# A change to a kernel

A Trainium2 kernel in raw Bass. Each change is traced through the code before it is run; then its result is given, and at the end why.

## The inputs

From the reference program:

~~~python
D_MODEL = 1024
BATCH = 1
SEQ = 2048
DEPTH = 1
D_MIX = D_MODEL
HG_HEADS = 4
HG_DK = 64
HG_DV = 64
HG_WIDTH = HG_HEADS * HG_DV
HG_CHUNK = 64
POOL_WINDOWS = (2, 4, 8, 16)
POOL_GROUPS = len(POOL_WINDOWS)
POOL_GDIM = 64
POOL_WIDTH = POOL_GROUPS * POOL_GDIM
ATT_HEADS = 8
ATT_KV_HEADS = 2
ATT_HDIM = 64
ATT_WIDTH = ATT_HEADS * ATT_HDIM
WINDOW = 128
ATT_BLOCK = WINDOW
D_FF = 2816
CONV_WIDTH = 3
EPS = 1e-6
IN_COLS = (HG_HEADS * HG_DK, HG_HEADS * HG_DK, HG_WIDTH, HG_WIDTH, POOL_WIDTH,
           ATT_WIDTH, ATT_KV_HEADS * ATT_HDIM, ATT_KV_HEADS * ATT_HDIM)
IN_SPLITS = tuple(int(s) for s in np.cumsum(IN_COLS)[:-1])
D_IN = sum(IN_COLS)
kernel_name = 'hymba_style_hybrid_block'
_drawn_inputs = setup_inputs
def setup_inputs(seed: int = 0) -> dict:
    key = jax.random.key(seed)
    ks = jax.random.split(key, 20)
    def nrm(k, shape, scale):
        return jax.random.normal(k, shape, jnp.float32) * scale
    return {
        'x': nrm(ks[0], (BATCH, SEQ, D_MODEL), 1.0),
        'c': nrm(ks[1], (BATCH, D_MODEL), 1.0),
        'w_ada': nrm(ks[2], (DEPTH, D_MODEL, 6 * D_MODEL), D_MODEL ** -0.5),
        'b_ada': nrm(ks[3], (DEPTH, 6 * D_MODEL), 0.01),
        'g_pre_mix': 1.0 + nrm(ks[4], (DEPTH, D_MODEL), 0.1),
        'g_post_mix': 1.0 + nrm(ks[5], (DEPTH, D_MODEL), 0.1),
        'w_in': nrm(ks[6], (DEPTH, D_MODEL, D_IN), D_MODEL ** -0.5),
        'hg_lb_logits': nrm(ks[7], (DEPTH, HG_HEADS * HG_DK), 1.0),
        'hg_norm': 1.0 + nrm(ks[8], (DEPTH, HG_DV), 0.1),
        'pool_w': nrm(ks[9], (DEPTH, POOL_GROUPS, POOL_GDIM, POOL_GDIM), POOL_GDIM ** -0.5),
        'pool_scale': 1.0 + nrm(ks[10], (DEPTH, POOL_WIDTH), 0.1),
        'attn_sinks': nrm(ks[11], (DEPTH, ATT_HEADS), 1.0),
        'w_out': nrm(ks[12], (DEPTH, D_MIX, D_MODEL), D_MIX ** -0.5),
        'g_pre_ffn': 1.0 + nrm(ks[13], (DEPTH, D_MODEL), 0.1),
        'g_post_ffn': 1.0 + nrm(ks[14], (DEPTH, D_MODEL), 0.1),
        'w_up': nrm(ks[15], (DEPTH, D_MODEL, 2 * D_FF), D_MODEL ** -0.5),
        'conv_w': nrm(ks[16], (DEPTH, CONV_WIDTH, 2 * D_FF), CONV_WIDTH ** -0.5),
        'conv_b': nrm(ks[17], (DEPTH, 2 * D_FF), 0.01),
        'w_down': nrm(ks[18], (DEPTH, D_FF, D_MODEL), D_FF ** -0.5),
    }
def setup_inputs(seed=0):
    import zlib
    import numpy as np
    out = dict(_drawn_inputs(seed))
    spreads = {}
    factors = {'b_ada': 3.644, 'attn_sinks': 8.0, 'conv_b': 8.0}
    for name, (base, spread) in spreads.items():
        noise = np.random.default_rng([zlib.crc32(name.encode()), seed]).standard_normal(out[name].shape)
        drawn = base * np.exp(spread * noise) if base else spread * noise
        out[name] = jnp.asarray(drawn.astype(out[name].dtype))
    for name, factor in factors.items():
        out[name] = (out[name] * factor).astype(out[name].dtype)
    return out
~~~

## The kernel

This version passes the check below. Parts that the changes do not touch are left out, as marked.

~~~python
import concourse.bass as bass
from concourse import mybir
from contextlib import ExitStack
P = 128
D = 1024
S = 2048
BT = 512
NB = S // BT
TT = BT // P
KD = D // P
DIN = 2048
FF = 2816
# ... lines 13 to 22 left out
UK = 8
RING = 4
IN_PAIRS = (2, 0, 4, 14, 6, 10, 12, 8)
U_IN, U_OUT = 16, 8
OFF_OUT = U_IN
# ... lines 28 to 30 left out
LG = NF - 1
ST0 = tuple(sum(NS[:f]) for f in range(NF))
# ... lines 33 to 44 left out
def sequence():
    up, down, n = {}, {}, U_IN + U_OUT
# ... lines 47 to 55 left out
UP_UNIT, DN_UNIT, UNITS = sequence()
assert UNITS % RING == 0
UP_OF = {n: key for key, n in UP_UNIT.items()}
DN_OF = {DN_UNIT[f] + q: (f, q) for f in range(LG) for q in range(7)}
def pair_of(n):
    if n in UP_OF:
        f, i, u = UP_OF[n]
        return (U_IN + U_OUT) // 2 + 2 * (ST0[f] + i) + u // 2, u % 2
    if n >= DN_UNIT[LG]:
        v = n - DN_UNIT[LG]
        return (U_IN + U_OUT) // 2 + 2 * STEPS + v // 2, v % 2
    return n // 2, n % 2
def width(n):
# ... lines 69 to 76 stand in the diff
        return name, b * (8 if q in COPIES else Y_ADDS) + (2 * of.index(q) + t + 1)
    return "y_added", b * Y_ADDS + (2 * len(ADDS) + (f - 1) * 14 + 2 * q + t + 1)
E_IN = U_IN
EVACS = E_IN + 4 * STEPS
# ... lines 81 to 100 left out
def hymba_block(nc, x, c, w_ada, b_ada, g_pre_mix, g_post_mix, w_in, hg_norm, pool_w, pool_scale,
# ... lines 102 to 115 left out
    split_w = nc.dram_tensor("split_w", [UNITS, P, 2, UK * P], fp32, kind="Internal").ap()
    ctx = ExitStack()
    with ctx:
        def sb(name, shape, dt=fp32, at=ctx):
            return at.enter_context(nc.sbuf_tensor(name, shape, dt))
        def sem(name):
# ... lines 122 to 133 stand in the diff
        xts.close()
        XT = sb("XT", [P, TT, D])
        T32 = sb("T32", [P, 2, BT])
# ... lines 137 to 146 left out
        AB = sb("AB", [P, 2, 2, KD])
        GC = sb("GC", [P, 2, KD])
        cact = sb("cact", [P, KD])
        CA = sb("CA", [P, KD, 32])
# ... lines 151 to 173 left out
        nrm = ExitStack()
        XN = sb("XN", [P, TT, D], fp32, nrm)
        nrm.close()
        mix = ExitStack()
        def mb(name, shape, dt=fp32):
            return sb(name, shape, dt, mix)
        GT = mb("GT", [P, TT, 256])
# ... lines 181 to 183 left out
        fst = ExitStack()
        F = sb("F", [P, 2, BT], fp32, fst)
        fst.close()
# ... lines 187 to 190 left out
        wide_a = ExitStack()
        AWA = sb("AWA", [P, 4, 512], fp32, wide_a)
        wide_a.close()
# ... lines 194 to 196 left out
        VH = mb("VH", [P, TT, 256])
# ... lines 198 to 201 left out
        early = ExitStack()
        UT = sb("UT", [P, 3, BT], fp32, early)
        KG = sb("KG", [P, 2, BT], fp32, early)
        ZB = sb("ZB", [P, 2, 2 * BT], fp32, early)
        wide = ExitStack()
        AWZ = sb("AWZ", [P, 4, 512], fp32, wide)
        wide.close()
        ZR = sb("ZR", [P, 2, 2 * TT, P // 2], fp32, early)
        early.close()
        late = ExitStack()
        SM = sb("SM", [P, 3, 4, WIN], fp32, late)
        PT = sb("PT", [P, 2, 2, 4, P], fp32, late)
        late.close()
        res = ExitStack()
        XR = sb("XR", [P, TT, D], fp32, res)
        res.close()
        mix.close()
        ffn = ExitStack()
# ... lines 220 to 229 left out
        ffn.close()
        pre = ExitStack()
# ... lines 232 to 239 left out
        pre.close()
        gk = ExitStack()
        AWG = sb("AWG", [P, 4, 512], fp32, gk)
        AWO = sb("AWO", [P, 4, 512], fp32, gk)
        gk.close()
# ... lines 245 to 250 left out
        ada_bank = lambda e: ADA_FIRST.index(e) if e < ADA_PRE else ADA_BANK
        ada_turn = lambda e: ADA_FIRST.index(e) if e < ADA_PRE else e
        unit_bank = lambda u, first: FILL_BANK if u >= 12 else u % ADA_BANK if first else u % RING
        ps = ctx.enter_context(nc.psum_tensor("ps", [P, 8, 512], fp32))
        names = """ada0 ada1 ada2 ada3 ada4 ada5 ada6 ada7 ada8 ada9 ada_taken ada_col ident_ready params2 mod_read ab_ready next_loaded next_sq next_r raw0 raw1 w_hi w_lo unit_done ada_mm params const_ready stage_tr stage_taken cact_ready dg_ready
          g_mm g_taken x_loaded out_stored prep_r xn_ready prep_tr t32_ready t32_hi xn_high y_read t32_split acc_taken softplus logk k_ready qk_ready
          b_ready q_softplus q_sub q_exp q_ready bexp qe_ready kdd kdexp kd_ready lev_sub lev_exp z_ready level_mm level_taken
          tok_tr tok_taken dstate_mm state_ready pool_ready pool_mm intra_mm hgo_mm hgo_taken oss_ready or_ready g_softplus g_sub g_exp o_squared o_ready hgt_tr
# ... lines 259 to 266 left out
        def split_place(n):
            hi, lo = (flat3(w(n % RING))[:, 0:width(n)] for w in (wh, wl))
            if n in DN_OF:
                return quarter(RAW_OF[DN_OF[n][1]]), hi, lo
            pair, half = pair_of(n)
# ... lines 272 to 276 left out
        def _(sp):
# ... lines 278 to 299 left out
            load(0, w_in_d[:, :, IN_PAIRS[0] * P:IN_PAIRS[0] * P + 256], KD)
            load_set(1)
            load_set(3)
            load(1, w_in_d[:, :, IN_PAIRS[1] * P:IN_PAIRS[1] * P + 256], KD)
            sp.wait_ge(s["w_lo"], 2)
            load(0, w_in_d[:, :, IN_PAIRS[2] * P:IN_PAIRS[2] * P + 256], KD)
# ... lines 306 to 315 left out
            def keep(n):
                src = slot_at(n % RING).rearrange("p a k n -> p a (k n)").bitcast(fp32)
                if width(n) == UK * P:
                    sp.dma_start(split_w[n], src).then_inc(s[f"kept{n % RING}"], 16)
                else:
                    sp.dma_start(split_w[n][:, :, 0:width(n)], src[:, :, 0:width(n)]).then_inc(s[f"kept{n % RING}"], 16)
            def fetch(b, n):
                slot = slot_of(b, n)
                if b == 1:
                    sp.wait_ge(s[f"kept{n % RING}"], 16 * (n // RING + 1))
                dst = slot_at(slot).rearrange("p a k n -> p a (k n)").bitcast(fp32)
                if width(n) == UK * P:
                    sp.dma_start(dst, split_w[n]).then_inc(s[f"pair{slot}"], 16)
                else:
                    sp.dma_start(dst[:, :, 0:width(n)], split_w[n][:, :, 0:width(n)]).then_inc(s[f"pair{slot}"], 16)
# ... lines 331 to 351 left out
            def first_block():
# ... lines 353 to 356 left out
                def load_pair(q, src):
                    free_raw(q)
                    load(q % 2, src, KD)
# ... lines 360 to 370 left out
                sp.wait_ge(s["prep_tr"], KD)
# ... lines 372 to 391 left out
                for q in range(U_OUT // 2):
                    load_half(OFF_OUT // 2 + q, w_out_d, 4 * ((q + 1) % 2), 4, q // 2)
                load_x(0)
                def load_up(k):
                    col = (k // 2) * 256 + (k % 2) * FF
                    load((OFF_OUT + U_OUT + 2 * k) // 2 % 2, w_up_d[:, :, col:col + 256], KD)
                for k in range(2):
                    free_raw((OFF_OUT + U_OUT) // 2 + k)
# ... lines 400 to 403 left out
                def load_last(p):
                    rows_ = 2 * ST0[LG] + 3 * (p % 2)
                    pair, _ = pair_of(DN_UNIT[LG] + 2 * p)
                    sp.dma_start(by512(flat3(raw[:, pair % 2, :, :])[:, 0:1536]),
                                 w_down_d[:, rows_:rows_ + 3, (p // 2) * 512:(p // 2) * 512 + 512]).then_inc(s[f"raw{pair % 2}"], 16)
                for n in range(OFF_OUT + U_OUT, UNITS):
# ... lines 410 to 425 left out
                for n in range(SLOTS):
                    if n < 2:
                        sp.wait_ge(s["w_lo"], UNITS)
                    else:
                        sp.wait_ge(s["unit_done"], UNITS + n - SLOTS + 1)
                        sp.wait_ge(s[f"kept{n - 2}"], 4 * UNITS)
                    fetch(1, n)
                store_out(0)
# ... lines 434 to 442 stand in the diff
                    refill(n)
                    if n == UP_UNIT[LG, 0, 2] and not last:
                        load_next(b)
                for u in range(0 if last else SLOTS):
                    sp.wait_ge(s["unit_done"], ub_ + (UNITS + u - SLOTS + 1))
# ... lines 448 to 455 left out
        def _(pool):
# ... lines 457 to 507 left out
            pool.wait_ge(s["w_lo"], RING)
            for n in range(RING, UNITS):
                pool.wait_ge(s["unit_done"], n - RING + 1)
# ... lines 511 to 533 left out
        def _(pe):
            mm, tr = nc.tensor.matmul, nc.tensor.transpose
# ... lines 536 to 541 left out
            def ada_rows(e):
                for h in range(2):
                    slot, use = ada_use(e, h)
                    pe.wait_ge(s[f"ada{slot}"], 16 * use)
                    for j in range(4):
                        ins = mm(ps[32 * j:32 * j + 32, ada_bank(e), :], CA[:, 4 * h + j, :], AW[slot][:, j, :],
                                 start=(h == 0), stop=(h == 1))
                ins.then_inc(s["ada_mm"], 1)
            def ada_columns(e):
                pe.wait_ge(s["ada_taken"], ada_turn(e) + 1)
                bank = ada_bank(e)
                for n in range(4):
                    ins = mm(ps[:, bank, n:n + 1], RB(e)[:, n * P:n * P + P], sel[:], start=True, stop=True)
# ... lines 555 to 569 left out
            def gate_rows(i):
                pe.wait_ge(s["dg_ready"], i + 1)
                mm(ps[:, G_BANKS[i], :], ones[:], DG(i),
                   start=True, stop=True).then_inc(s["g_mm"], 1)
            def one_block(b, first, last=False):
                ub_, eb_, tb = b * UNITS, b * EVACS, b * 20 + 8
                def weights(n):
                    if first:
# ... lines 578 to 584 stand in the diff
                    mm(ps[:, bank, :], w, hTl[:, k, :], start=False, stop=False)
                    ins = mm(ps[:, bank, :], wl(slot)[:, k, :], hTh[:, k, :], start=False, stop=(k == KD - 1))
                    if k == KD - 1:
                        ins.then_inc(s["unit_done"], 1)
                def mixed(k, t):
                    if k >= 4:
                        return ATT[:, t, 0, k - 4, :], ATT[:, t, 1, k - 4, :]
                    return hTh[:, k, t * P:t * P + P], hTl[:, k, t * P:t * P + P]
                def product_tm(u, n, ks, ph, parts, first, last, bank_free=None):
                    flat = lambda w, j: w(slot_of(b, u)).rearrange("p k n -> p (k n)")[:, j * 512:j * 512 + 512]
                    for t in range(TT):
                        if bank_free:
                            pe.wait_ge(s[bank_free[0]], bank_free[1] + t)
                        for j, k in enumerate(ks):
                            h, l = parts(k, t)
                            f, e = first and j == 0, last and j == len(ks) - 1
                            mm(ps[:, 4 * n + t, :], h, flat(wh, j), start=f, stop=False)
                            mm(ps[:, 4 * n + t, :], l, flat(wh, j), start=False, stop=False)
                            ins = mm(ps[:, 4 * n + t, :], h, flat(wl, j), start=False, stop=e)
                        if last and t < TT - 1:
                            ins.then_inc(s["tile_done"], 1)
                    ins.then_inc(s["unit_done"], 1)
                def k_tiles(u, k0, k1, halfway=None):
                    if k0 == 0:
                        weights(u)
                        if u > 12:
                            pe.wait_ge(s["acc_taken"], eb_ + u)
                        elif u == 12:
                            pe.wait_ge(s["level_taken"], b * 13 + 11)
                        elif first and u >= ADA_BANK:
                            pe.wait_ge(s["acc_taken"], u - ADA_BANK + 1)
                        elif not first and u >= RING:
                            pe.wait_ge(s["acc_taken"], eb_ + (u - RING + 1))
                    for k in range(k0, k1):
                        if u == 0:
                            pe.wait_ge(s["t32_split"], tb - 8 + k + 1)
                        if halfway and k in halfway:
                            halfway[k]()
# ... lines 623 to 629 stand in the diff
                        ada_rows(ADA_AFTER[u])
                def transposed(k, bank, tiles):
                    for t in tiles:
                        ins = tr(ps[:, bank, t * P:t * P + P], XN[:, t, k * P:k * P + P], ident[:])
                    return ins
                def token_major(xs, src, level=0):
# ... lines 636 to 642 stand in the diff
                def two_tiles(buf, a0, g):
                    return lambda i: buf[:, a0 + i % 2, (2 * g + i // 2) * P:(2 * g + i // 2) * P + P]
# ... lines 645 to 652 stand in the diff
                        fenced(s["qk_ready"], b + 1)
                    for t in range(TT):
                        for j in range(2):
                            for c in range(2):
                                for par in range(2):
# ... lines 658 to 660 left out
                                    if o:
                                        col = (2 * t + j) * 32
                                        ins = mm(ps[to, 4 + 2 * (o % 2) + par, col:col + 32],
                                                 ZB[r, (o - 1) % 2, j * BT + tok0:j * BT + tok0 + 64],
                                                 ZR[r, (o - 1) % 2, j * TT + t, 32 * c:32 * c + 32], start=True, stop=True)
                                    else:
                                        col = 2 * t + j
                                        ins = mm(ps[to, 4 + par, col:col + 1], R[r, j, tok0:tok0 + 64], ones[r, 0:1],
                                                 start=True, stop=True)
                    ins.then_inc(s["level_mm"], 1)
                if first:
# ... lines 672 to 683 left out
                    for k in range(5, KD):
# ... lines 685 to 692 left out
                    for k in range(4, KD):
# ... lines 694 to 697 left out
                def scores(x_):
# ... lines 699 to 701 left out
                    for j in range(2):
                        for c in range(2):
                            for par in range(2):
                                r = slice(64 * par, 64 * par + 64)
                                tok0 = t * P + 64 * c
                                ins = mm(ps[64 * c:64 * c + 64, 2 * (x_ % 2) + par, j * 256:j * 256 + 192],
# ... lines 708 to 713 stand in the diff
                        for h in range(HH):
                            col = (n // 2) * P + (h // 2) * 64
                            ins = mm(ps[64 * (h % 2):64 * (h % 2) + 64, 4 + n % 2, col:col + 64],
                                     KDT[r, n // 2, h * 64:h * 64 + 64], VH[r, n // 2, h * 64:h * 64 + 64],
                                     start=True, stop=True)
                    ins.then_inc(s["dstate_mm"], 1)
                def tokens_v():
                    pe.wait_ge(s["acc_taken"], eb_ + 6)
                    token_major((0, 1), [two_tiles(UT, 0, g) for g in range(2)])
                def tokens_va():
                    pe.wait_ge(s["acc_taken"], eb_ + 8)
                    token_major((2,), [lambda i: UT[:, 2, i * P:i * P + P]], 1)
                def tokens_k():
                    pe.wait_ge(s["kd_ready"], b + 1)
                    token_major((3, 4), [two_tiles(KG, 0, g) for g in range(2)], 3)
                def tokens_g():
                    pe.wait_ge(s["acc_taken"], eb_ + 10)
                    token_major((5, 6), [two_tiles(UT, 0, g) for g in range(2)])
                for u in range(2 if first else 0, 6):
                    if not first and u < 2:
                        pe.wait_ge(s["t32_ready"], tb - 1 + u)
                    if not first and u < 4:
                        pe.wait_ge(s["y_added"], b * Y_ADDS - 8 + u + 1)
# ... lines 737 to 743 stand in the diff
                level(2, 2)
                unit(8, {3: tokens_va})
# ... lines 746 to 752 stand in the diff
                k_tiles(12, 0, 2)
                pe.wait_ge(s["acc_taken"], eb_ + 12)
                fenced(s["k_copied"], b * 4 + 4)
# ... lines 756 to 758 left out
                if first:
                    pe.wait_ge(s["mod_read"], ADA_SETS - ADA_PRE)
                scores(1)
                k_tiles(12, 2, KD)
                def pooling():
                    fenced(s["pool_ready"], b + 1)
                    for a in range(2):
                        for q in range(2):
                            r = slice(64 * q, 64 * q + 64)
                            to = slice(64 * (q ^ a), 64 * (q ^ a) + 64)
                            ins = mm(ps[to, 5 + a, :], PW[r, a, to], R[r, a, :], start=True, stop=True)
                    ins.then_inc(s["pool_mm"], 1)
                def recurrence():
                    place = lambda t, h: (4 + h % 2, slice(t * P + (h // 2) * 64, t * P + (h // 2) * 64 + 64))
                    for t in range(TT):
                        for h in range(HH):
                            bank, cols = place(t, h)
                            for c in range(2):
                                r = slice(64 * c, 64 * c + 64)
                                ins = mm(ps[r, bank, cols], A[r, t, h, :], VH[r, t, h * 64:h * 64 + 64],
# ... lines 779 to 783 left out
                    for t in range(TT):
                        for h in range(HH):
                            bank, cols = place(t, h)
                            r = slice(64 * (h % 2), 64 * (h % 2) + 64)
                            for par in range(2):
                                cidx = 2 * t + par
                                ins = mm(ps[64 * par:64 * par + 64, bank, cols],
# ... lines 791 to 803 left out
                def weighted_values(x_):
# ... lines 805 to 811 left out
                    for c in range(2):
                        for par in range(2):
                            mm(ps[64 * par:64 * par + 64, 5 + c, 0:128], VA[:, t + 1, kv] if c else VS[:, t, kv],
                               PT[:, x_ % 2, 1, 2 * par:2 * par + 2, 64 * c:64 * c + 64], start=True, stop=False)
                    fenced(s["p_masked"], b * 16 + 2 * x_ + 2)
                    for c in range(2):
                        r = slice(64 * c, 64 * c + 64)
                        for par in range(2):
                            ins = mm(ps[64 * par:64 * par + 64, 5 + c, 0:128], VD[r, t, kv],
# ... lines 821 to 825 left out
                for x_ in range(8):
                    if x_ == 2:
                        pe.wait_ge(s["acc_taken"], eb_ + 14)
# ... lines 829 to 835 left out
                def out_unit(u):
                    i = u % 4
                    weights(OFF_OUT + u)
# ... lines 839 to 842 left out
                    product_tm(OFF_OUT + u, u // 4, OUT_K[i], 0, mixed, i == 0, i == 3,
                               None)
                def last_out_units():
                    flat = lambda w, v, j: w(slot_of(b, OFF_OUT + v)).rearrange("p k n -> p (k n)")[:, j * 512:j * 512 + 512]
                    for t in range(TT):
                        for v in (6, 7):
                            if t == 0:
                                weights(OFF_OUT + v)
                            for j, k in enumerate(OUT_K[v % 4]):
                                h, l = mixed(k, t)
                                mm(ps[:, 4 + t, :], h, flat(wh, v, j), start=False, stop=False)
                                mm(ps[:, 4 + t, :], l, flat(wh, v, j), start=False, stop=False)
                                ins = mm(ps[:, 4 + t, :], h, flat(wl, v, j), start=False, stop=(v == 7 and j == 1))
                            if t == TT - 1:
                                ins.then_inc(s["unit_done"], 1)
# ... lines 858 to 868 left out
                pe.wait_ge(s["acc_taken"], eb_ + E_IN)
                hgrn_channels(1, 7)
                for u in range(1, U_OUT - 2):
                    if u == 2:
                        pooling()
                    if u == 4:
                        pe.wait_ge(s["t32_ready"], tb + 4)
                        if first:
                            pe.wait_ge(s["g_taken"], 4)
                    out_unit(u)
                    if first and u in (1, 3):
# ... lines 880 to 906 left out
                def up_units(f, i, us):
                    for u in us:
# ... lines 909 to 912 left out
                        pe.wait_ge(s["acc_taken"], eb_ + (E_IN + at - 3))
# ... lines 914 to 918 left out
                def first_two_up_units():
                    n = UP_UNIT[0, 0, 0]
                    for k in range(KD + 1):
                        if k < 2:
                            weights(n + k)
                            pe.wait_ge(s["t32_ready"], tb + (4 + k + 1))
                            pe.wait_ge(s["acc_taken"], eb_ + (E_IN + k - 3))
# ... lines 926 to 930 left out
                def up_tile(n, k):
# ... lines 932 to 936 left out
                    if k == KD - 1:
                        ins.then_inc(s["unit_done"], 1)
                def down_unit(f, q):
                    n = DN_UNIT[f] + q
                    weights(n)
                    for t in range(2):
                        if q < 2 and f == 0:
                            pe.wait_ge(s["t32_ready"], tb + 12)
                        elif q == 2:
                            pe.wait_ge(s["acc_taken"], eb_ + (E_IN + 4 * (ST0[f] + 1) + 2 + t + 1))
# ... lines 947 to 949 left out
                        tok = slice(t * P, t * P + P)
                        bank = BANK[q] + t
                        for k in range(2):
                            pe.wait_ge(s["p_ready"], b * (2 * STEPS) + (2 * (ST0[f] + k) + (1 if LEFT[q] < 3 else 2)))
                            h, l = pTh[:, k, LEFT[q], tok], pTl[:, k, LEFT[q], tok]
                            w_hi_, w_lo_ = (flat3(w(slot_of(b, n)))[:, k * 512:k * 512 + 512] for w in (wh, wl))
# ... lines 956 to 960 left out
                    ins.then_inc(s["unit_done"], 1)
# ... lines 962 to 990 left out
                def last_down_units():
# ... lines 992 to 994 left out
                    for t in range(TT):
                        for i, n in enumerate(units):
                            for j, k in enumerate(DN_K[2 + i]):
                                h, l = hidden(k, t)
                                w_hi_, w_lo_ = (flat3(w(slot_of(b, n)))[:, j * 512:j * 512 + 512] for w in (wh, wl))
# ... lines 1000 to 1002 left out
                            if t == TT - 1:
                                ins.then_inc(s["unit_done"], 1)
# ... lines 1005 to 1022 left out
        def _(act):
            act.preload_act_table_set("natural_log_exp_and_others")
            def high(n):
                src, hi, _ = split_place(n)
                act.activation(hi, src, ACT.Copy).then_inc(s["w_hi"], 1)
# ... lines 1028 to 1037 left out
            def ada_take(e):
                act.wait_ge(s["ada_mm"], ada_turn(e) + 1)
                act.activation(RB(e), ps[:, ada_bank(e), :], ACT.Copy).then_inc(s["ada_taken"], 1)
# ... lines 1041 to 1053 left out
            for k in range(KD):
# ... lines 1055 to 1068 left out
            def one_block(b, first, last=False):
                ub_, eb_, tb = b * UNITS, b * EVACS, b * 20 + 8
                step = Steps(act, s["act_steps"], b * ACT_STEPS)
                def refill(n):
                    if n >= UNITS or not first:
                        return
                    act.wait_ge(s["unit_done"], n - RING + 1)
                    act.wait_ge(s[f"kept{n % RING}"], 16 * (n // RING))
# ... lines 1077 to 1082 left out
                    else:
                        pair, _ = pair_of(n)
                        act.wait_ge(s[f"raw{pair % 2}"], 16 * (pair // 2 + 1))
                    high(n)
                def modulation(u):
                    if first and u in ADA_AFTER:
# ... lines 1089 to 1091 left out
                        act.activation(MOD[:, 16 + 4 * i:20 + 4 * i], ps[:, ADA_BANK, 0:4], ACT.Copy).then_inc(s["mod_read"], 1)
# ... lines 1093 to 1095 left out
                def tile_done(n, t):
                    if t < TT - 1:
                        act.wait_ge(s["tile_done"], b * 12 + (3 * n + t + 1))
                    else:
                        act.wait_ge(s["unit_done"], ub_ + (OFF_OUT + 4 * n + 4))
# ... lines 1101 to 1104 left out
                def to32(q, src, scale=None, bias=None):
                    act.wait_ge(s["t32_split"], tb + (q - 1))
                    if scale is None:
                        ins = act.activation(T32[:, q % 2, :], src, ACT.Copy)
# ... lines 1109 to 1117 left out
                def take(e, dst):
                    act.activation(dst, ps[:, unit_bank(e, first), :], ACT.Copy).then_inc(s["acc_taken"], 1)
                def done(u):
                    act.wait_ge(s["unit_done"], ub_ + (u + 1))
                for u in range(2):
                    done(u)
                    take(u, F[:, u, :])
# ... lines 1125 to 1127 left out
                act.wait_ge(s["acc_taken"], eb_ + 2)
                if not first:
# ... lines 1130 to 1133 left out
                for u in (2, 3):
                    done(u)
                    take(u, Q[:, u - 2, :])
# ... lines 1137 to 1144 left out
                act.wait_ge(s["acc_taken"], eb_ + 4)
                step(act.activation(QE[:], Q[:], ACT.Abs))
                step(act.activation(QE[:], QE[:], ACT.Exp, scale=-1.0))
                act.activation(QE[:], QE[:], ACT.Ln, bias=ones[:, 0:1]).then_inc(s["q_softplus"], 1)
                act.wait_ge(s["logk"], b + 1)
# ... lines 1150 to 1157 stand in the diff
                act.activation(T1[:], B[:], ACT.Exp).then_inc(s["bexp"], 1)
# ... lines 1159 to 1173 stand in the diff
                level_exp(1)
                for kv in range(2):
                    for ph in range(2):
                        act.activation(KT[64 * ph:64 * ph + 64, kv, WIN:], F[64 * kv:64 * kv + 64, 0, :], ACT.Copy)\
                           .then_inc(s["k_copied"], 1)
                refill_in(6)
                done(7)
                take(7, UT[:, 2, :])
                level_exp(2)
                refill_in(7)
# ... lines 1184 to 1196 stand in the diff
                refill_in(10)
                def exps(x_):
                    act.wait_ge(s["row_max"], b * 8 + x_ + 1)
                    v = x_ % 3
# ... lines 1201 to 1205 left out
                def probs_copy(x_):
# ... lines 1207 to 1209 left out
                    act.activation(PT[:, x_ % 2, 1].rearrange("p n q -> p (n q)"), ps[:, 4, :], ACT.Copy)\
# ... lines 1211 to 1217 left out
                def att_high(x_):
                    t, hh = x_ % 4, x_ // 4
                    act.wait_ge(s["pv_mm"], b * 8 + x_ + 1)
                    act.activation(ATT[:, t, 0, 2 * hh:2 * hh + 2, :].rearrange("p j (c q) -> p j c q", c=2),
# ... lines 1222 to 1228 stand in the diff
                act.activation(flatT2, flatT2, ACT.Ln, bias=ones[:, 0:1]).then_inc(s["g_softplus"], 1)
                done(11)
                take(11, AQ[:, 1, :])
# ... lines 1232 to 1237 left out
                take(12, AQ[:, 2, :])
# ... lines 1239 to 1247 left out
                for x_ in range(8):
                    if x_ == 1:
                        done(13)
                        take(13, AQ[:, 3, :])
                        refill_in(13)
                    if x_ == 4:
                        done(14)
                        take(14, PV[:, 0, 16:])
# ... lines 1256 to 1268 left out
                take(15, PV[:, 1, 16:])
# ... lines 1270 to 1274 left out
                refill(OFF_OUT + 4)
                refill(OFF_OUT + 5)
# ... lines 1277 to 1279 left out
                if first:
                    for i in range(4):
                        if i == 2:
                            refill(OFF_OUT + 6)
                        act.wait_ge(s["g_mm"], i + 1)
                        act.activation(G[:, i // 2, (i % 2) * 512:(i % 2) * 512 + 512], ps[:, G_BANKS[i], :], ACT.Copy)\
# ... lines 1286 to 1298 left out
                for u in range(3, U_OUT - 2):
                    refill(OFF_OUT + u + 4)
# ... lines 1301 to 1315 left out
                for k in range(KD):
                    prep(1, k)
                for u in (2, 3):
                    refill(OFF_OUT + U_OUT + u)
                def up_step(f, i):
                    st_ = ST0[f] + i
                    m, jb = b * (4 * STEPS) + 4 * st_, b * (2 * STEPS) + 2 * st_
                    def take_up(u):
                        n = UP_UNIT[f, i, u]
                        act.wait_ge(s["unit_done"], ub_ + (n + 1))
# ... lines 1326 to 1333 left out
                        refill(n + RING)
# ... lines 1335 to 1350 left out
                    if f == LG:
                        for u in range(2):
                            act.wait_ge(s["prod_ready"], jb + (u + 1))
                            act.activation(hidden_at(pTh, 2 * i + u), flat(P32[:, 2 * u:2 * u + 2, :]), ACT.Copy).then_inc(s["ph_ready"], 1)
                        return
                    act.wait_ge(s["prod_ready"], jb + 2)
                    act.activation(flat(pTh[:, i, 0:3, :]), flat(P32[:, 1:4, :]), ACT.Copy).then_inc(s["ph_ready"], 1)
                    act.wait_ge(s["sums_ready"], b * ST0[LG] + (st_ + 1))
                    act.activation(flat(pTh[:, i, 3:7, :]), flat(P32[:, 4:8, :]), ACT.Copy).then_inc(s["ph_ready"], 1)
                def down(f):
                    for q in range(7):
                        n = DN_UNIT[f] + q
                        for t in range(2 if f == 0 and q in COPIES else 0):
                            if t:
                                act.wait_ge(s["unit_done"], ub_ + (n + 1))
# ... lines 1366 to 1368 left out
                            act.activation(Y[:, t0 + t, half * 512:half * 512 + 512], ps[:, BANK[q] + t, :],
                                           ACT.Copy).then_inc(s["y_copied"], 1)
# ... lines 1371 to 1412 left out
        def _(dve):
# ... lines 1414 to 1455 left out
            def split_first(k):
                dve.wait_ge(s["t32_ready"], k + 1)
                pre_(V.tensor_copy(hTh[:, k, :], T32[:, k % 2, :]))
                tt(hTl[:, k, :], T32[:, k % 2, :], hTh[:, k, :].bitcast(fp32), ALU.subtract).then_inc(s["t32_split"], 1)
# ... lines 1460 to 1485 left out
            def one_block(b, first, last=False):
                eb_, tb = b * EVACS, b * 20 + 8
# ... lines 1488 to 1495 left out
                def split(q, k):
                    dve.wait_ge(s["t32_ready"], tb + (q + 1))
                    V.tensor_copy(hTh[:, k, :], T32[:, q % 2, :]).then_inc(s["t32_hi"], 1)
# ... lines 1499 to 1547 left out
                def row_max(x_):
# ... lines 1549 to 1553 left out
                    if first and t == 0:
                        pre_(V.tensor_copy(quarters[0:64, :, 1, :], wide_(negs[0:64])))
                    step(V.copy_predicated(quarters[:, :, 2, :], wide_(older[:, 0, :]).bitcast(i32),
                                           wide_(negs[:]) if first and t == 0 else quarters[:, :, 0, :]))
# ... lines 1558 to 1581 left out
                def window_pairs(a):
                    dve.wait_ge(s["acc_taken"], eb_ + 15 + a)
# ... lines 1584 to 1620 left out
                for o in range(1, len(LEVELS)):
                    level_take(o)
                    if o + 1 < len(LEVELS):
                        level_sub(o + 1)
                        if first and o + 2 == len(LEVELS):
# ... lines 1626 to 1635 left out
                            ins.then_inc(s["state_ready"], 1)
                            dve.wait_ge(s["state_ready"], b * 8 + n + 1)
                        else:
                            step(ins)
# ... lines 1640 to 1646 stand in the diff
                row_max(0)
                level_take(len(LEVELS))
                row_max(1)
                normalised(0)
# ... lines 1651 to 1654 left out
                for g in range(2):
                    dve.wait_ge(s["o_squared"], b * 2 + g + 1)
                    tt(pairs(O[:])[:, g], ps[:, 4 + g, :].rearrange("p (t j n) -> p t j n", t=TT, n=HD), pairs(GT[:])[:, g],
# ... lines 1658 to 1688 left out
                if first:
# ... lines 1690 to 1694 left out
                def tile_done(ph, n, t):
                    if t < TT - 1:
                        dve.wait_ge(s["tile_done"], b * 12 + (6 * ph + 3 * n + t + 1))
                    else:
                        dve.wait_ge(s["unit_done"], b * UNITS + ((DN_UNIT[LG] if ph else OFF_OUT) + 4 * n + 4))
# ... lines 1700 to 1719 left out
                for k in range(KD):
# ... lines 1721 to 1729 left out
                def finished(t, part):
                    dve.wait_ge(s["fin_r"], b * 2 * TT + TT + t + 1)
                    stt(XT[:, t, part], XN[:, t, part], rs[:, 3, t:t + 1], XT[:, t, part], ALU.mult, ALU.add)\
                        .then_inc(s["fin_done"], 1)
                def down(f):
                    for q in range(7):
                        for t in range(0 if f == 0 and q in COPIES else 2):
                            if t:
                                dve.wait_ge(s["unit_done"], b * UNITS + (DN_UNIT[f] + q + 1))
# ... lines 1739 to 1746 left out
                def last_down():
                    sums_ = b * Y_ADDS + Y_SUMS
                    if not last:
                        for k in range(KD):
# ... lines 1751 to 1763 left out
                def up_step(f, i):
                    st_ = ST0[f] + i
                    m, jb = b * (4 * STEPS) + 4 * st_, b * (2 * STEPS) + 2 * st_
                    def conv(u):
# ... lines 1768 to 1772 left out
                        ts(halo[:, col, :], ps[:, u, BT - 2:], 1.0, None, ALU.mult).then_inc(s["acc_taken"], 1)
# ... lines 1774 to 1785 left out
                    def hidden_low(part):
                        dve.wait_ge(s["ph_ready"], jb + (part + 1))
# ... lines 1788 to 1849 left out
~~~

## The check

Each version is built for the chip and then run in the instruction-level simulator with its race detector on. The run must end, and the outputs must be finite and agree with the reference within bounds. A version can fail by a data race, a semaphore race, a deadlock, NaN or inf, wrong values, a read of memory that it has not written, or a refusal by the build. The simulator fills memory that was never written with NaN and refuses most reads of bytes that still belong to an earlier tile. The race detector takes semaphore waits and drains, with what follows from them, as order. Queue order serves between TensorE's matmuls and transposes, except in the row-tile case below; on another engine it does not order a compute instruction's write after an earlier compute instruction's read, whatever the distance. It also counts as data races, when nothing orders them, two engines on one PSUM bank and 32-partition quadrant, reads included; two matmuls from different row tiles of one tiling mode into one bank and quadrant; and two Pool instructions in which different Q7 cores both read or both write the same 16 partitions, the cores being counted from each operand's start partition. A wait on an engine's compute instruction covers its earlier compute instructions. Most reads of SBUF or PSUM bytes last written under another tensor's name are refused, padding included.

## Change 1, to the kernel above

~~~diff
--- before.py
+++ after.py
@@ -69,8 +69,21 @@
     return 512 * len(DN_K[(n - DN_UNIT[LG]) % 4]) if n >= DN_UNIT[LG] else 1024
 SLOTS = 6
 LATER = (4, 5, 0, 1, 2, 3)
+TILES = {4: 0, 5: 1, 8: 2, 9: 3}
+IN_TURN = {0: 0, 1: 1, 2: 2, 3: 3, 4: 4, 5: 5, 8: 0, 9: 1, 6: 2, 7: 3, 10: 2, 11: 3, 12: 4, 13: 5, 14: 0, 15: 1}
+ORDER = tuple(IN_TURN) + tuple(range(U_IN, UNITS))
+TURN = tuple(IN_TURN[n] if n < U_IN else (n - U_IN + 2) % SLOTS for n in range(UNITS))
+SLOT_FREE = {8: 1, 9: 2, 6: 3, 7: 4, 10: 7, 11: 8, 12: 10, 13: 10, 14: 10, 15: 10}
+TOK = {2: 1, 3: 2, 4: 3}
 def slot_of(b, n):
-    return LATER[((b - 1) * UNITS + n) % SLOTS] if b else n % RING
+    return LATER[TURN[n]] if b else n % RING
+def fetched(b, n):
+    same = [m for m in ORDER if TURN[m] == TURN[n]]
+    return (b - 1) * len(same) + same.index(n) + 1
+def freed(n):
+    return SLOT_FREE[n] if n < U_IN else n - SLOTS + 1
+def tok_count(b, x_):
+    return 7 + 3 * (b - 1) + TOK[x_] if b else x_ + 1
 def evac(b, f, q, t):
     if f == 0:
         name, of = ("y_copied", COPIES) if q in COPIES else ("y_added", ADDS)
@@ -122,12 +135,12 @@
             return ctx.enter_context(nc.semaphore(name))
         hTh = sb("hTh", [P, KD, BT], f32r)
         hTl = sb("hTl", [P, KD, BT], f32r)
-        wt = sb("wt", [P, RING, 2, UK, P], f32r)
-        more = ExitStack()
-        wt_more = sb("wt_more", [P, SLOTS - RING, 2, UK, P], f32r, more)
-        more.close()
+        every = ExitStack()
+        wt = sb("wt", [P, SLOTS, 2, UK, P], f32r, every)
+        every.close()
+        sb("wt_place", [P, RING, 2, UK, P], f32r)
         raw = sb("raw", [P, 2, UK, 256])
-        slot_at = lambda v: wt[:, v, :, :, :] if v < RING else wt_more[:, v - RING, :, :, :]
+        slot_at = lambda v: wt[:, v, :, :, :]
         wh, wl = (lambda v: slot_at(v)[:, 0, :, :]), (lambda v: slot_at(v)[:, 1, :, :])
         xts = ExitStack()
         ATT = sb("ATT", [P, TT, 2, AH // 2, P], f32r, xts)
@@ -434,9 +447,9 @@
             def later_block(b, last):
                 ub_ = b * UNITS
                 def refill(n):
-                    sp.wait_ge(s["unit_done"], ub_ + (n - SLOTS + 1))
+                    sp.wait_ge(s["unit_done"], ub_ + freed(n))
                     fetch(b, n)
-                for u in range(SLOTS, OFF_OUT + SLOTS):
+                for u in ORDER[SLOTS:OFF_OUT + SLOTS]:
                     refill(u)
                 load_x(b)
                 for n in range(OFF_OUT + SLOTS, UNITS):
@@ -578,7 +591,7 @@
                         pe.wait_ge(s["w_hi"], n + 1)
                         pe.wait_ge(s["w_lo"], n + 1)
                     else:
-                        pe.wait_ge(s[f"pair{slot_of(b, n)}"], 16 * (((b - 1) * UNITS + n) // SLOTS + 1))
+                        pe.wait_ge(s[f"pair{slot_of(b, n)}"], 16 * fetched(b, n))
                 def k_tile(slot, k, bank):
                     w = wh(slot)[:, k, :]
                     mm(ps[:, bank, :], w, hTh[:, k, :], start=(k == 0), stop=False)
@@ -623,7 +636,25 @@
                         if first and k == 2 and u - 1 in ADA_AFTER:
                             ada_columns(ADA_AFTER[u - 1])
                         k_tile(slot_of(b, u), k, unit_bank(u, first))
+                def tile_unit(t, u, halfway):
+                    if t == 0:
+                        for n in TILES:
+                            weights(n)
+                    pe.wait_ge(s["acc_taken"], eb_ + (u - RING + 1))
+                    v = slot_of(b, 4)
+                    for k in range(KD):
+                        if halfway and k in halfway:
+                            halfway[k]()
+                        h, l = (y[:, k, t * P:t * P + P] for y in (hTh, hTl))
+                        w_hi_, w_lo_ = (wt[:, v:v + 4, part, k, :] for part in range(2))
+                        mm(ps[:, u % RING, :], h, w_hi_, start=(k == 0), stop=False)
+                        mm(ps[:, u % RING, :], l, w_hi_, start=False, stop=False)
+                        ins = mm(ps[:, u % RING, :], h, w_lo_, start=False, stop=(k == KD - 1))
+                    ins.then_inc(s["unit_done"], 1)
                 def unit(u, halfway=None):
+                    if not first and u in TILES:
+                        tile_unit(TILES[u], u, halfway)
+                        return
                     k_tiles(u, 0, KD, halfway)
                     if first and u in ADA_AFTER:
                         pe.wait_ge(s["mod_read"], ADA_AFTER[u] - ADA_PRE)
@@ -636,7 +667,7 @@
                     if level:
                         pe.wait_ge(s["level_taken"], b * 13 + (2 * level + 1))
                     for x_, f in zip(xs, src):
-                        pe.wait_ge(s["tok_taken"], b * 7 + (x_ - 1)) if x_ > 1 else None
+                        pe.wait_ge(s["tok_taken"], tok_count(b, x_ - 2)) if x_ > (1 if first else 3) else None
                         for i in range(4):
                             ins = tr(ps[:, 6 + x_ % 2, i * P:i * P + P], f(i), ident[:])
                         ins.then_inc(s["tok_tr"], 1)
@@ -645,8 +676,8 @@
                 def level(o, tok):
                     if o >= 2:
                         pe.wait_ge(s["level_taken"], b * 13 + (2 * o - 3))
-                    if tok and o % 2:
-                        pe.wait_ge(s["tok_taken"], b * 7 + tok)
+                    if o % 2 and (first or o > 1):
+                        pe.wait_ge(s["tok_taken"], tok_count(b, tok - 1 if first else min(tok - 1, 4)))
                     if o:
                         fenced(s["z_ready"], b * 6 + o)
                     else:
@@ -708,6 +739,8 @@
                                          AQ[r, 2 * hh + j, tok0:tok0 + 64], KT[r, hh, tok0:tok0 + 192], start=True, stop=True)
                     ins.then_inc(s["s_mm"], 1)
                 def chunk_states():
+                    if not first:
+                        pe.wait_ge(s["acc_taken"], eb_ + 10)
                     fenced(s["level_taken"], b * 13 + 9)
                     for n in range(NC):
                         r = slice(64 * (n % 2), 64 * (n % 2) + 64)
@@ -737,7 +770,7 @@
                     unit(u)
                 if not first:
                     pe.wait_ge(s["y_added"], b * Y_ADDS)
-                unit(6, {3: tokens_v})
+                unit(6, {3: tokens_v} if first else None)
                 level(0, 2)
                 level(1, 2)
                 unit(7)
@@ -746,7 +779,7 @@
                 level(3, 3)
                 unit(9)
                 level(4, 3)
-                unit(10, {1: tokens_k, 5: tokens_g})
+                unit(10, {1: tokens_k, 5: tokens_g} if first else {1: tokens_k})
                 level(5, 7)
                 chunk_states()
                 unit(11)
@@ -1150,8 +1183,12 @@
                 act.activation(K[:], F[:], ACT.Exp).then_inc(s["k_ready"], 1)
                 act.wait_ge(s["q_sub"], b + 1)
                 act.activation(QE[:], QE[:], ACT.Exp).then_inc(s["q_exp"], 1)
+                def take_tile(u):
+                    t = TILES[u]
+                    act.activation(VH[:, t, :], ps[:, u % RING, 0:256], ACT.Copy)
+                    act.activation(GT[:, t, :], ps[:, u % RING, 256:512], ACT.Copy).then_inc(s["acc_taken"], 1)
                 done(4)
-                take(4, UT[:, 0, :])
+                take(4, UT[:, 0, :]) if first else take_tile(4)
                 refill_in(4)
                 act.wait_ge(s["b_ready"], b * 2 + 2)
                 step(act.activation(EB[:], B[:].rearrange("p a (n w) -> p a n w", w=CH)[:, :, :, CH - 1], ACT.Exp))
@@ -1159,15 +1196,16 @@
                 act.wait_ge(s["kdd"], b + 1)
                 act.activation(T2[:], T2[:], ACT.Exp).then_inc(s["kdexp"], 1)
                 done(5)
-                take(5, UT[:, 1, :])
+                take(5, UT[:, 1, :]) if first else take_tile(5)
                 refill_in(5)
                 def token_tile(x_, dst):
-                    act.wait_ge(s["tok_tr"], b * 7 + x_ + 1)
+                    act.wait_ge(s["tok_tr"], tok_count(b, x_))
                     act.activation(dst, ps[:, 6 + x_ % 2, :], ACT.Copy).then_inc(s["tok_taken"], 1)
                 def pair_tile(x_, buf, g):
                     token_tile(x_, buf[:, 2 * g:2 * g + 2, :].rearrange("p t n -> p (t n)"))
-                pair_tile(0, VH, 0)
-                pair_tile(1, VH, 1)
+                if first:
+                    pair_tile(0, VH, 0)
+                    pair_tile(1, VH, 1)
                 done(6)
                 take(6, F[:, 0, :])
                 act.wait_ge(s["acc_taken"], eb_ + 7)
@@ -1184,13 +1222,14 @@
                 token_tile(2, VA[:, 1:, :].rearrange("p t n -> p (t n)"))
                 for u in (8, 9):
                     done(u)
-                    take(u, UT[:, u - 8, :])
+                    take(u, UT[:, u - 8, :]) if first else take_tile(u)
                     level_exp(u - 5)
                     refill_in(u)
                 pair_tile(3, KDT, 0)
                 pair_tile(4, KDT, 1)
-                pair_tile(5, GT, 0)
-                pair_tile(6, GT, 1)
+                if first:
+                    pair_tile(5, GT, 0)
+                    pair_tile(6, GT, 1)
                 done(10)
                 take(10, AQ[:, 0, :])
                 level_exp(5)
@@ -1222,7 +1261,8 @@
                                    ps[:, 5:7, 0:128].rearrange("p c (j q) -> p j c q", j=2), ACT.Copy)\
                        .then_inc(s["att_hi"], 1)
                 act.wait_ge(s["kd_ready"], b + 1)
-                act.wait_ge(s["tok_taken"], b * 7 + 7)
+                act.wait_ge(s["tok_taken"], tok_count(b, 6 if first else 4))
+                act.wait_ge(s["acc_taken"], eb_ + 10)
                 flatT2 = T2[:].rearrange("p a n -> p (a n)")
                 step(act.activation(flatT2, GT[:].rearrange("p t n -> p (t n)"), ACT.Abs))
                 step(act.activation(flatT2, flatT2, ACT.Exp, scale=-1.0))
@@ -1640,7 +1680,7 @@
                 dve.wait_ge(s["g_softplus"], b + 1)
                 flatGT = GT[:].rearrange("p t n -> p (t n)")
                 stt(flat(T2), flatGT, 0.0, flat(T2), ALU.min, ALU.subtract).then_inc(s["g_sub"], 1)
-                dve.wait_ge(s["tok_taken"], b * 7 + 3)
+                dve.wait_ge(s["tok_taken"], tok_count(b, 2))
                 tt(VD[:], VA[:, 0:TT, :], VA[:, 1:, :], ALU.subtract).then_inc(s["vd_ready"], 1)
                 V.tensor_copy(VS[0:64], VA[64:128, 0:TT, :]).then_inc(s["vd_ready"], 1)
                 V.tensor_copy(VS[64:128], VA[0:64, 1:, :]).then_inc(s["vd_ready"], 1)
~~~

### Trace

1. Hunks in order.
- Constants `TILES`, `IN_TURN`, `ORDER`, `TURN`, `SLOT_FREE`, `TOK`; new `slot_of`, `fetched`, `freed`, `tok_count`.
- `wt` becomes one 6-slot tensor, closed at once; `wt_place` holds 4 slots; `raw` follows.
- SP `refill`: waits `freed(n)`, walks `ORDER`.
- PE `weights`: `pair{slot}` count from `fetched`.
- PE `tile_unit` for u = 4, 5, 8, 9 in later blocks: banks `u % RING`, moving operand `wt[:, v:v+4, part, k, :]`.
- PE `token_major`, `level`: `tok_taken` counts; `chunk_states` gains `acc_taken`; `tokens_v`, `tokens_g` dropped for b > 0.
- ACT `take_tile` writes `VH`, `GT`; pair tiles 0, 1, 5, 6 dropped for b > 0; `tok_*` counts; added `acc_taken` wait.
- DVE `tok_taken` count before `VD`.

2. Memory and names. One slot is 2·8·128·4 = 8192 bytes; `wt_place` takes 32 KiB, as the old `wt` did, so `raw` (16 KiB) lies over slots 4 and 5 of the new `wt`. Block 0 uses `n % RING`, slots 0 to 3, written as `wt`. Slots 4, 5 are written by `fetch` through `slot_at`, name `wt`, after `sp.wait_ge(s["w_lo"], UNITS)`, before any read as `wt`. `wt_place` is never accessed. Space is unchanged.

3. Slots. `TURN` for n = 0..15: 0,1,2,3,4,5,2,3,0,1,2,3,4,5,0,1; n = 16 gives 2, 17 gives 3. Through `LATER`: units 4, 5, 8, 9 have turns 4, 5, 0, 1, slots 2, 3, 4, 5. `v = slot_of(b, 4) = 2`, so `wt[:, 2:6, part, k, :]` is units 4, 5, 8, 9 in order, [128, 4, 128], slot step 2048 elements, 512 output columns, one bank. By `IN_PAIRS`, units 4, 5 are columns 512..767 and units 8, 9 columns 768..1023; these are the units whose transposes filled `VH` and `GT`. So `0:256` to `VH[:, t]` and `256:512` to `GT[:, t]` match the old token-major layout, t = 0..3 for u = 4, 5, 8, 9. The three products h·hi, l·hi, h·lo have the form of `product_tm`; `start=(k == 0)` opens the bank.

4. Is a slot overwritten before its reader finishes? PE order, read from the printed calls up to unit 12, is units 0..15; `unit_done` reaches `ub_ + u + 1` after unit u. SP order: 8, 9, 6, 7, 10..15, 16..29.
- 8 into turn 0 after unit 0 (1); 9 after unit 1 (2); 6 after unit 2 (3); 7 after unit 3 (4).
- 10 into turn 2 after unit 6 (7); 11 after unit 7 (8).
- 12, 13, 14, 15 into turns 4, 5, 0, 1, read by all four tile units, last unit 9 (10).
- 16 into turn 2: `freed` = 11, unit 10 done; 17: 12; 18 (turn 4, unit 12): 13; 20 (turn 0, unit 14): 15; 22 (turn 2, unit 16): 17.
Each wait names the last reader.

5. Deadlock on this ring? Tile unit 4 needs 8 and 9, which need only units 0 and 1. Unit 6 needs the fetch gated at 3; unit 10 at 7; unit 12 at 10. Every gate is an earlier PE unit, and SP's gates rise monotonically: 1,2,3,4,7,8,10,10,10,10,11. No cycle.

6. Block boundary. The next block's first six fetches wait `ub_ + UNITS + u - SLOTS + 1`, so unit `UNITS - 6 + u` must hold turn u: `(UNITS - 6 - 16 + 2) % 6 = 0`, that is `UNITS % 6 == 2`. The old formula rotated by block; the new one does not. With `UNITS % 4 == 0`, is the residue 2? `E_IN + 4 * STEPS` with FF = 2816 = 22·128 gives 44 up units, STEPS = 11. Down units: 7·LG plus the last group; `tile_done` uses `DN_UNIT[LG] + 4 * n + 4`, n = 0, 1, so 8. Total 24 + 44 + 8 + 7·LG = 76 + 7·LG; divisibility by 4 forces LG to be a multiple of 4. `down_unit` uses two steps per group; LG = 4 leaves 3 steps, 6 k-tiles, matching `load_last`'s `3 * (p % 2)` rows. UNITS = 104, 104 mod 6 = 2; TURN[98] = 84 % 6 = 0. The boundary closes. `NS` itself is left out.

7. `fetched`. Turn 0 in `ORDER`: 0, 8, 14, then 20, 26, ..., 98 (14 more), 17. Turn 2: 2, 6, 10, then 16..100 (15), 18. Unit 8 at b = 1: 2, wait 32; at b = 2: 17 + 2 = 19. `ORDER` matches SP's issue order. After the first fetch into a slot, each fetch into it is gated by the `unit_done` of the slot's last reader, before which PE had waited for the earlier count, so one DMA per `pair` semaphore is in flight. For block 1, `kept{n - 2}` guards n = 2..5 into slots 0..3, unchanged since TURN[n] = n there. The `b == 1` `kept` waits are all below `4 * UNITS`.

8. Token counts. Block 0 gives 7; later blocks x_ = 2, 3, 4. b = 1: 8, 9, 10; b = 2: 11, 12, 13; b = 3: 14..16. PE and ACT both drop the same four. ACT's `tok_tr` waits agree. `level(o)` odd: o = 1 skipped; o = 3, tok 3: `TOK[2]`; o = 5, tok 7: `TOK[4]`. First block: `tok_count(0, tok - 1) = tok`, as before. DVE: `TOK[2]`. No missing key.

9. Banks 6, 7 with dropped waits. x_ = 2 writes bank 6 after `level_taken` ≥ b·13 + 3, which covers level 1's readers. x_ = 3 (bank 7) follows `level_taken` ≥ b·13 + 7; x_ = 4 waits `tok_count(b, 2)`. Level 1 writes banks 6, 7 with no token tile before it in the block; earlier readers belong to the previous block, behind `pe.wait_ge(s["y_added"], b * Y_ADDS)` and `fenced(z_ready)`. The other users of these banks are partly left out. `tokens_v` took `acc_taken` ≥ eb_ + 6 with it and `tokens_g` eb_ + 10. Unit 9 writes bank 1 after `eb_ + 6`; unit 10's `k_tiles` waits `eb_ + 7`; `tokens_va` keeps `eb_ + 8`. `chunk_states` restores `eb_ + 10`.

10. `take_tile`. Only the second copy increments; by the check's rule a wait on it covers the `VH` copy. Bank reuse: unit 8 waits `eb_ + 5`, take of unit 4. Readers of `VH`: `chunk_states` waits `eb_ + 10`, `recurrence` follows it. ACT's `Abs` of `GT` gains `acc_taken` ≥ eb_ + 10; DVE's reads follow `g_softplus`. Does `done(4)` order these writes after the previous block's reads of `VH`, `GT`? PE reads of `VH` precede unit 4 on the same queue. DVE's `GT` reads precede its `y_added` increments, and PE waits `y_added` ≥ b·Y_ADDS − 7.. before units 0 to 3. ACT's own `Abs` is ordered by `step`.

11. Aliasing. `VH`, `GT` are now written before the full `y_added` wait. They live in `mix`, and `ffn` tensors opened after `mix.close()` share those bytes, as does `XN` those of `GT`. ACT already takes `F` and `Q` in that window and took `UT` at `done(4)`; lines 1129 to 1133 hold a `not first` step, and the `ffn` layout is left out, so an overlap with a still-read tensor cannot be shown from printed lines.

12. Weighing. Slot assignment, counts, boundary residue and layouts close on printed lines. The riskiest printed access is the four-slot read in `tile_unit`, closed by `weights(n)` over `TILES` and `SLOT_FREE` = 10 for units 12 to 15. The open point is step 11, a possible race on aliased bytes. The forecast is a pass.

Verdict before the run: it passes the check (chance of passing: 66 in 100).

### Result

The version passed the check. It also gave the right result on a Trainium2 chip.

## Why change 1 passed

A near version read memory that it had not written, or went out of bounds:

~~~text
RuntimeError: Attempt to read data for sbuf tensor wt_all (id: 8) accessed memory that's potentially conflicting with
  - wt (line 133, 
~~~

From that version to this one:

~~~diff
--- before.py
+++ after.py
@@ -137,12 +137,9 @@
         hTl = sb("hTl", [P, KD, BT], f32r)
         every = ExitStack()
-        wt_all = sb("wt_all", [P, SLOTS, 2, UK, P], f32r, every)
+        wt = sb("wt", [P, SLOTS, 2, UK, P], f32r, every)
         every.close()
-        wt = sb("wt", [P, RING, 2, UK, P], f32r)
-        more = ExitStack()
-        wt_more = sb("wt_more", [P, SLOTS - RING, 2, UK, P], f32r, more)
-        more.close()
+        sb("wt_place", [P, RING, 2, UK, P], f32r)
         raw = sb("raw", [P, 2, UK, 256])
-        slot_at = lambda v: wt[:, v, :, :, :] if v < RING else wt_more[:, v - RING, :, :, :]
+        slot_at = lambda v: wt[:, v, :, :, :]
         wh, wl = (lambda v: slot_at(v)[:, 0, :, :]), (lambda v: slot_at(v)[:, 1, :, :])
         xts = ExitStack()
@@ -650,5 +647,5 @@
                             halfway[k]()
                         h, l = (y[:, k, t * P:t * P + P] for y in (hTh, hTl))
-                        w_hi_, w_lo_ = (wt_all[:, v:v + 4, part, k, :] for part in range(2))
+                        w_hi_, w_lo_ = (wt[:, v:v + 4, part, k, :] for part in range(2))
                         mm(ps[:, u % RING, :], h, w_hi_, start=(k == 0), stop=False)
                         mm(ps[:, u % RING, :], l, w_hi_, start=False, stop=False)
~~~

The most fragile access is the moving operand of `tile_unit`, `wt[:, v:v + 4, part, k, :]` with `v = slot_of(b, 4)` = 2. It spans slots 2 to 5, which the old layout split between `wt` (4 slots) and `wt_more` (2 slots). The deciding rule is the check's: most reads of bytes last written under another tensor's name are refused, and the near version's was.

The line that keeps it right is `slot_at = lambda v: wt[:, v, :, :, :]`. Every `fetch` writes through it, so slots 2 to 5 are written as `wt` before `tile_unit` reads them as `wt`; the `weights(n)` waits over `TILES` order those DMAs. `wt_place` only reserves 32 KiB, so that `raw` still lies over slots 4 and 5, and no printed line accesses it.

The near version read `wt_all[:, v:v + 4, part, k, :]` while `slot_at` still wrote `wt` and `wt_more`. Its message names `wt_all` as the tensor read and `wt` as the conflict; the rest is cut off. The reading instruction is not named, but `tile_unit` holds the only printed use of `wt_all`. The diff between the two versions changes only declarations and names; the bytes and waits are the same, so that refusal is a matter of names (the near version was not run on a chip).

The trace in hindsight. The forecast was right. Step 2 decided it: slots are written through `slot_at` under the name `wt` before the four-slot read, the point where the near version failed. The slots, gates and counts of steps 3, 4 and 7 recount correctly (17 units on turn 0, 18 on turn 2). Two details are off. In step 4, `ORDER[SLOTS:OFF_OUT + SLOTS]` is `ORDER[6:22]`, so the changed loop ends at unit 21, not 29; the later units follow `load_x(b)` with the same `freed` waits. In step 7, the `kept` waits are not all below `4 * UNITS`: for the last four units `16 * (n // RING + 1)` equals it. Neither slip alters an order that the forecast relied on.

Step 6 inferred STEPS = 11, LG = 4 and UNITS = 104 without `NS`; the pass agrees with residue 2. Steps 9 and 10 leaned on left-out users of banks 6, 7 and on unprinted DVE order. The pass settles step 11 for the detector: it reported no race on the earlier writes of `VH` and `GT`.

To carry over. When a new operand spans a buffer that was declared as two tensors, check that the last write of those bytes before the read uses the name that the new reader uses, and that a placeholder still fixes the offsets of the tensors declared after it.
